# A change to a kernel

A Trainium2 kernel in Tile. Each change is traced through the code before it is run; then its result is given, and at the end why.

## The inputs

From the reference program:

~~~python
D_MODEL = 1024
BATCH = 1
SEQ = 1024
DEPTH = 1
HEAD_DIM = 64
D_MIX = D_MODEL
GM_GROUPS = 4
GM_WIDTH = GM_GROUPS * HEAD_DIM
GM_CHUNK = 128
NSA_HEADS = 8
NSA_KV_HEADS = 2
NSA_WIDTH = NSA_HEADS * HEAD_DIM
NSA_KV_WIDTH = NSA_KV_HEADS * HEAD_DIM
CMP_BLOCK = 32
CMP_STRIDE = 16
CMP_HIDDEN = 2 * HEAD_DIM
SLC_BLOCK = 64
N_SLC = 16
WINDOW = 512
Q_BLOCK = 128
N_BRANCH = 3
HG_HEADS = 4
HG_WIDTH = HG_HEADS * HEAD_DIM
HG_CHUNK = 64
N_GROUPS = 4
EXPERTS_PER_GROUP = 4
N_EXPERTS = N_GROUPS * EXPERTS_PER_GROUP
TOP_K = 2
D_EXPERT = 512
IN_SPLITS = (GM_WIDTH, GM_WIDTH, NSA_WIDTH) + (NSA_KV_WIDTH,) * 6 + (N_BRANCH * NSA_HEADS,) + (HG_WIDTH,) * 4
IN_COLS = 2 * GM_WIDTH + NSA_WIDTH + 6 * NSA_KV_WIDTH + N_BRANCH * NSA_HEADS + 4 * HG_WIDTH
DEEPNORM_ALPHA = (2.0 * DEPTH) ** 0.25
DEEPNORM_BETA = (8.0 * DEPTH) ** -0.25
LN_EPS = 1e-5
RMS_EPS = 1e-6
NEG_INF = -1e30
FORCE_SELECT = 1e4
kernel_name = 'hybrid_gmlp_nsa_hgrn2_hmoe_deepnorm'
~~~

The reference program's inputs, by name, type and shape:

~~~text
x: float32 [1, 1024, 1024]
w_in: float32 [1, 1024, 2840]
gm_v_gain: float32 [1, 256]
gm_v_bias: float32 [1, 256]
gm_w_s: float32 [1, 4, 128, 128]
gm_b_s: float32 [1, 4, 128]
cmp_pos: float32 [1, 2, 32, 64]
cmp_w1: float32 [1, 2, 2048, 128]
cmp_w2: float32 [1, 2, 128, 64]
nsa_gate_b: float32 [1, 24]
hg_lower: float32 [1, 256]
out_gain: float32 [1, 1024]
w_out: float32 [1, 1024, 1024]
ln1_g: float32 [1, 1024]
ln1_b: float32 [1, 1024]
router_group_w: float32 [1, 1024, 4]
router_group_b: float32 [1, 4]
router_expert_w: float32 [1, 1024, 16]
router_expert_b: float32 [1, 16]
exp_w_gate: float32 [1, 16, 1024, 512]
exp_w_up: float32 [1, 16, 1024, 512]
exp_w_down: float32 [1, 16, 512, 1024]
ln2_g: float32 [1, 1024]
ln2_b: float32 [1, 1024]
~~~

## The kernel

This version passes the check below. Parts that the changes do not touch are left out, as marked.

~~~python
from contextlib import ExitStack
from itertools import chain
import concourse.bass as bass
import concourse.tile as tile
from concourse import mybir
F32 = mybir.dt.float32
F32R = mybir.dt.float32r
I32 = mybir.dt.int32
AF = mybir.ActivationFunctionType
OP = mybir.AluOpType
AX = mybir.AxisListType.X
PSUM = bass.MemoryType.PSUM
DRAM = bass.MemoryType.DRAM
T = 1024
D = 1024
KD = 8
NT = 8
# ... lines 18 to 21 left out
C_GU, C_GV, C_NQ, C_KC, C_VC, C_KS, C_VS, C_KW, C_VW, C_NG, C_HQ, C_HF, C_HI, C_HG = (
    0, 256, 512, 1024, 1152, 1280, 1408, 1536, 1664, 1792, 1816, 2072, 2328, 2584)
NB = 128
ROUTE_AT = (3, *range(5, 14))
LEVELS = (64, 32, 16, 8, 4, 2, 1)
def row_bcast(ap, n):
    return bass.AP(tensor=ap.tensor, offset=ap.offset, ap=[[0, 128], [1, n]])
def f(ap):
    return ap.bitcast(F32)
class InOrder:
    def __init__(self, tc, engine):
        self.tc, self.engine = tc, engine
    def __getattr__(self, name):
        return lambda *a, **k: self.tc.keep_in_program_order(getattr(self.engine, name)(*a, **k))
class Trunk:
# ... lines 37 to 41 left out
    def split(self, hi, lo, src, hi_eng=None, lo_eng=None):
        self.high(hi, src, hi_eng)
        self.low(lo, src, hi, lo_eng)
    def high(self, hi, src, eng=None):
        A, V, G = self.engines
        if eng == "v":
            V.tensor_copy(hi, src)
        elif eng == "g":
            G.tensor_scalar(hi, src, 1.0, 0.0, OP.mult, OP.add)
        else:
            A.activation(hi, src, AF.Copy)
    def low(self, lo, src, hi, eng=None):
        A, V, G = self.engines
        (G if eng == "g" else V).tensor_tensor(lo, src, f(hi), OP.subtract)
# ... lines 56 to 91 left out
    def pool(self, ctx, name, bufs=1, **k):
        return ctx.enter_context(self.tc.tile_pool(name=name, bufs=bufs, reuse_waits="tile", **k))
    def phase1(self, ctx_nsa, ctx_q, x1d, acc):
        nc, tc, I = self.nc, self.tc, self.i
# ... lines 96 to 99 left out
        xs = [[p1.tile([128, KD, 512], F32R, name=f"x{p}{half}") for p in "hl"] for half in range(2)]
        wp = self.pool(ctx_q, "wst")
        w_in = I["w_in"][0].rearrange("(k p) c -> p k c", p=128)
        loads = [0]
        def load_w(*parts):
            n = sum(c for _, c in parts)
            wh, wl = [wp.tile([128, KD, 280], F32R, name=f"w{p}{loads[0] % 2}") for p in "hl"]
            loads[0] += 1
            for k in range(0, KD, 2):
                raw = wp.tile([128, 2, 280], F32, name="wraw", bufs=2)
# ... lines 110 to 115 left out
        def feature_major(w, col, half, tag="pj"):
# ... lines 117 to 121 left out
            q = [pool.tile([128, 512], F32R, name=f"q{p}") for p in "hl"]
# ... lines 123 to 132 left out
        def rest(wk):
# ... lines 134 to 138 left out
            self.wo = self.w_out(0, lambda: wp.tile([128, 2, 280], F32, name="wraw", bufs=2).rearrange("p a b -> p (a b)")[:, 0:512], "ggg")
# ... lines 140 to 144 left out
        with ExitStack() as ctx:
# ... lines 146 to 156 left out
            def token_major(w, c):
                wh, wl, n = w
# ... lines 159 to 179 left out
            with ExitStack() as c2:
# ... lines 181 to 195 left out
                for c in range(NT):
                    nc.vector.tensor_copy(hi[:, c], token_major(w, c)[:, :256])
                for j in range(2):
                    for hh in range(2):
                        self.hgrn(hp, fl[j, hh], hq[j, hh], hi, yc, j, hh)
                w = load_w((C_HG, 256))
                for c in range(NT):
                    nc.scalar.activation(hgt[:, c], token_major(w, c)[:, :256], AF.Copy)
                for c0, dst in ((C_GV, gv), (C_GU, gu)):
# ... lines 205 to 211 stand in the diff
            self.KCM = ns.tile([128, 2, 64], F32R, name="kcm")
            self.VCM = ns.tile([128, 2, 2, 128], F32R, name="vcm")
            gw = self.pool(ctxg, "gw")
            pos = ns.tile([128, 2, 16], F32, name="pos")
            posr = gw.tile([32, 128], F32, name="posr")
            nc.sync.dma_start(posr, I["cmp_pos"][0].rearrange("i (lp r) d -> (i lp) (r d)", r=2))
# ... lines 218 to 221 left out
            nc.gpsimd.tensor_tensor(hgt, hgt, gain[:, None, 256:512].to_broadcast([128, NT, 256]), OP.mult)
# ... lines 223 to 232 left out
            with ExitStack() as c2:
# ... lines 234 to 238 left out
                for a in (x1d, acc):
                    nc.sync.dma_start(a[T:T + 128], z[:, 0:a.shape[-1]])
                for half in range(2):
                    for t in range(2):
                        query(cw, feature_major(wq, 128 * t, half), t, half)
                    if half == 0:
                        for _ in compress:
                            pass
                        self.router(cw)
                wv, wk = load_w((C_VS, 128), (C_VW, 152)), load_w((C_KS, 128), (C_KW, 128))
# ... lines 249 to 254 stand in the diff
            for c in range(NT):
                pj = token_major(wv, c)
                self.split(self.V[:, c, :, 0:64], self.V[:, c, :, 64:128], pj[:, 0:256].rearrange("p (v d) -> p v d", d=64))
                nc.vector.tensor_tensor(self.gate[:, c], pj[:, 256:280], ngb, OP.add)
            nc.scalar.activation(self.gate, self.gate, AF.Exp, scale=-1.0)
            nc.vector.tensor_scalar(self.gate, self.gate, 1.0, None, OP.add)
            nc.vector.reciprocal(self.gate, self.gate)
            for br in range(2):
                keys(feature_major(wk, 128 * br, 0), br, 0)
            self.rest = rest(wk)
    def gmlp(self, pool, gu, gv, gain):
        nc, ps, I = self.nc, self.ps, self.i
# ... lines 267 to 280 left out
        on = pool.tile([128, 1], F32, name="on")
# ... lines 282 to 316 left out
    def compress(self, pool, feature_major, w, w1, pos, zero):
        nc, ps, I = self.nc, self.ps, self.i
# ... lines 319 to 371 left out
    def head_norm(self, pool, y, g, ss):
# ... lines 373 to 378 left out
        yv = y.rearrange("p c (e d) -> p (c e) d", d=64)
# ... lines 380 to 383 left out
    def hgrn_consts(self, hp):
        nc, I = self.nc, self.i
# ... lines 386 to 415 left out
        self.S = [[hp.tile([128, 128], F32, name=f"S{j}{p}") for p in range(2)] for j in range(2)]
# ... lines 417 to 419 left out
    def hgrn(self, hp, fl, hq, hi, yc, j, hh):
        nc, ps = self.nc, self.ps
# ... lines 422 to 464 left out
        A = hp.tile([128, 4, 2, 128], F32, name="A", bufs=1)
# ... lines 466 to 507 left out
    def phase2(self, ctx_q, x1d, acc):
        nc, I = self.nc, self.i
        with ExitStack() as ctx:
            wk = self.wk = self.pool(ctx, "att", side="right")
# ... lines 512 to 515 left out
            ys = {}
            next(self.rest)
            ahead = [self.scores(*units[0])]
            self.jobs, self.routing = 0, iter(())
            for n, (c, kv) in enumerate(units):
                if n + 1 < len(units):
                    ahead.append(self.scores(*units[n + 1]))
                if c not in ys:
                    y = ys[c] = wk.tile([128, D], F32, name="y", bufs=2)
                    nc.sync.dma_start(y[:, 0:256], self.yac[c * 128:(c + 1) * 128, 0:256])
                    nc.sync.dma_start(y[:, 768:1024], self.yac[c * 128:(c + 1) * 128, 256:512])
                self.values(c, kv, ahead[n], ys[c])
                if n == 0:
                    next(self.rest)
                    ctx_q.close()
                    wl = self.wl = self.pool(ctx, "mix")
# ... lines 532 to 538 stand in the diff
                    for _ in self.routing:
                        pass
                    self.jobs = 0
                    self.routing = self.project_out(done, ys[done], self.wo, x1d, acc)
                    if done == NT - 2:
# ... lines 544 to 551 stand in the diff
        for k in range(4):
            o = 0
            while o < D:
                r = raw()
                to = slice(o, o + r.shape[-1])
                self.nc.sync.dma_start(r, self.i["w_out"][0, 128 * (4 * half + k):128 * (4 * half + k + 1), to])
                self.split(w[0][:, k, to], w[1][:, k, to], r, None, eng[n % len(eng)])
                o, n = to.stop, n + 1
        return [[w[p][:, k] for p in range(2)] for k in range(4)]
    def scores(self, c, kv):
        nc, ps, wk = self.nc, self.ps, self.wk
# ... lines 563 to 565 left out
        for p in range(2):
            t = wk.tile([128, 4, 128], F32R, name=f"q{p}", bufs=2)
            src = self.qd[p].rearrange("(h p) t -> p h t", p=64)[:, 4 * kv:4 * kv + 4, c * 128:(c + 1) * 128]
# ... lines 569 to 572 left out
        P = [[None] * 4 for _ in range(3)]
        co = wk.tile([128, 3, 4], F32, name="co", bufs=4)
        gates = self.gate[:, c, 12 * kv:12 * kv + 12].rearrange("p (h b) -> p b h", b=3)
# ... lines 576 to 585 left out
        S = ps.tile([128, 1024], F32, name="S", bufs=2)[:, 0:256].rearrange("p (h k) -> p h k", h=4)
# ... lines 587 to 594 left out
        P[0] = pc
        weigh(0)
        for br in range(2):
# ... lines 598 to 601 left out
            for h0 in range(0, 4, per):
                S = ps.tile([128, 1024], F32, name="S", bufs=2)
# ... lines 604 to 619 left out
                        pt = self.wl.tile([128, width], F32, name="p0", bufs=5) if width == 1024 else wk.tile([128, width], F32, name="p1", bufs=6)
# ... lines 621 to 627 left out
    def values(self, c, kv, P, y):
        nc, ps, wk = self.nc, self.ps, self.wk
# ... lines 630 to 637 left out
            Tp = ps.tile([128, 4, 128], F32, name="T", bufs=3)
# ... lines 639 to 655 left out
        Tp = ps.tile([128, 4, 128], F32, name="T", bufs=3)
# ... lines 657 to 664 left out
        nc.vector.tensor_reduce(ss, sq, axis=AX, op=OP.add)
# ... lines 666 to 668 left out
        nc.vector.tensor_tensor(yo.rearrange("p (h d) -> p h d", d=64), yb, ss[:, :, None].to_broadcast([128, 4, 64]), OP.mult)
        nc.gpsimd.tensor_tensor(yo, yo, self.gainb[:, 256 * kv:256 * kv + 256], OP.mult)
    def project_out(self, c, y, wo, x1d, acc, last=False):
        nc, ps, wk, I = self.nc, self.ps, self.wl, self.i
        rows = slice(c * 128, (c + 1) * 128)
        yt = [wk.tile([128, KD, 128], F32R, name=f"yt{p}", bufs=1) for p in range(2)]
        for g in range(2):
            Tp = ps.tile([128, 4, 128], F32, name="T", bufs=3)
# ... lines 677 to 683 stand in the diff
            po = ps.tile([128, 512], F32, name="T", bufs=3)
            self.mm3(po, KD, lambda k: [yt[p][:, k] for p in range(2)], lambda k: [wo[k][p][:, s] for p in range(2)])
            nc.vector.scalar_tensor_tensor(x[:, s], x[:, s], ALPHA, po, OP.mult, OP.add)
        rs = self.deviation(wk, x)
        steps = self.choose(c, x, rs, x1d, acc, last)
        next(steps)
        self.layer_norm(x, rs, [self.lnp[:, i] for i in range(2)], eng="gggg" if last else "gg")
        return steps
    def deviation(self, pool, x, eps=LN_EPS, parts=False, bufs=2):
        A, V, G = self.engines
        st = pool.tile([128, 2, 6], F32, name="lnst", bufs=bufs)
        mv = pool.tile([128, 2], F32, name="lnmv", bufs=bufs)
        rs = pool.tile([128, 2], F32, name="lnrs", bufs=bufs)
        def first():
# ... lines 698 to 709 left out
    def layer_norm(self, x, rs, gb, eng="gg", parts=False):
        A, V, G = self.engines
        halves = [slice(2 * D // len(eng) * h, 2 * D // len(eng) * (h + 1)) for h in range(len(eng) // 2)]
        def norm(s):
            A.activation(x[:, s], x[:, s], AF.Identity, bias=rs[:, 1:2], scale=rs[:, 0:1])
        def affine(h, s):
            for i, op in enumerate((OP.mult, OP.add)):
                (V if eng[2 * h + i] == "v" else G).tensor_tensor(x[:, s], x[:, s], gb[i][:, s], op)
        if parts:
            return lambda: [norm(s) for s in halves], lambda: [affine(h, s) for h, s in enumerate(halves)]
        for h, s in enumerate(halves):
# ... lines 721 to 727 stand in the diff
        self.slot, self.eight, self.full, self.tok = t("slot", 128), t("eight", 16), t("full", 7), t("tok", NT)
        self.pow2 = t("pow2", 16)
        for e in range(16):
            G.memset(self.pow2[:, e:e + 1], float(1 << e))
        G.iota(self.slot, pattern=[[1, 128]], base=0, **io)
        G.iota(self.eight, pattern=[[8, 16]], base=0, **io)
        G.iota(self.full, pattern=[[128, 7]], base=128, **io)
        G.iota(self.tok, pattern=[[128, NT]], base=-T, channel_multiplier=1, allow_small_or_imprecise_dtypes=True)
        self.li = f(self.idx)
        G.iota(self.li, pattern=[[0, NB]], base=T, channel_multiplier=1, allow_small_or_imprecise_dtypes=True)
        self.M, self.Ms, self.seen = t("M", NT, 2, 16), t("Ms", NT, 16), t("seen", NT + 1, 16)
        G.memset(self.seen[:, 0], 0.0)
        self.before, self.lower = t("before", 128), t("lower", 4, 4)
        G.affine_select(self.before, self.ones, pattern=[[1, 128]], compare_op=OP.is_gt, fill=0.0, base=0, channel_multiplier=-1)
# ... lines 742 to 744 left out
    def router(self, tmp):
        nc, cp, ps, I = self.nc, self.cp, self.ps, self.i
        rb, lnf, wb = [tmp.tile([128, *sh], F32, name=n) for n, sh in (("rb", (20,)), ("lnf", (2, KD)), ("wb", (KD, 20)))]
        self.ones, self.wg, self.sums = [cp.tile([128, *sh], F32, name=n) for n, sh in (("ones", (128,)), ("wg", (KD, 20)), ("sums", (2, 20)))]
# ... lines 749 to 759 left out
        nc.tensor.matmul(p, self.ones, ws, start=True, stop=True)
        nc.vector.tensor_copy(self.sums[:, 0], p[:, 0])
        nc.vector.tensor_tensor(self.sums[:, 1], p[:, 1], rb, OP.add)
    def choose(self, c, x, rs, x1d, acc, last):
        nc, ps, wk, t = self.nc, self.ps, self.wl, self.rt
        V = InOrder(self.tc, nc.vector) if last else nc.vector
        xt = wk.tile([128, KD, 128], F32R, name="yt0", bufs=1)
        for g in range(2):
            Tp = ps.tile([128, 4, 128], F32, name="T", bufs=3)
            for u in range(4):
                nc.tensor.transpose(Tp[:, u], x[:, (4 * g + u) * 128:(4 * g + u + 1) * 128], self.ident)
            nc.scalar.activation(f(xt[:, 4 * g:4 * g + 4]), Tp, AF.Copy)
        yield
        pl = ps.tile([128, 20], F32, name="T", bufs=3)
        for k in range(KD):
            nc.tensor.matmul(pl, f(xt[:, k]), self.wg[:, k], start=(k == 0), stop=(k == KD - 1))
# ... lines 776 to 784 stand in the diff
        V.tensor_tensor(gt, gt, eq, OP.add)
        V.tensor_reduce(rank, gt.rearrange("p g j i -> p (g j) i"), axis=AX, op=OP.add)
        og = t("og", 4)
        V.tensor_scalar(og, rank[:, 0:4], 0.0, None, OP.is_equal)
        ranked = lambda o, n, op: V.scalar_tensor_tensor(o.rearrange("p (g j) -> p g j", j=4), rank[:, 4:20].rearrange("p (g j) -> p g j", j=4),
                                                         n, og[:, :, None].to_broadcast([128, 4, 4]), op, OP.mult)
        ranked(self.Ms[:, c], 2.0, OP.is_lt)
        for i in range(2):
# ... lines 793 to 803 stand in the diff
        G.tensor_tensor(dm, M[:, 1], M[:, 0], OP.subtract)
        G.tensor_tensor(dm, dm, L[:, 4:20], OP.mult)
        V.tensor_reduce(gm, L[:, 0:4], axis=AX, op=OP.max, negate=True)
        nc.scalar.activation(eg, L[:, 0:4], AF.Exp, bias=gm, accum_out=gs)
        yield
        V.tensor_reduce(df, dm, axis=AX, op=OP.add)
        nc.scalar.activation(df, df, AF.Exp)
        yield
        V.scalar_tensor_tensor(out, M[:, 1], df, M[:, 0], OP.mult, OP.add)
        yield
        V.tensor_scalar(w, df, ALPHA, ALPHA, OP.mult, OP.add)
        yield
        V.tensor_tensor(w, w, gs, OP.mult)
        yield
# ... lines 818 to 841 stand in the diff
        V.tensor_reduce(fl(e8), flat(me), axis=AX, op=OP.add)
        turn()
        V.tensor_tensor(mp, M, pp[:, :, None].to_broadcast([128, C, 2, 16]), OP.mult)
        V.tensor_reduce(fl(place), flat(mp), axis=AX, op=OP.add)
        turn()
        V.tensor_tensor(qk, fl(place)[:, :, None].to_broadcast([128, 2 * C, 7]), self.full[:, None].to_broadcast([128, 2 * C, 7]), OP.is_ge)
        V.tensor_reduce(fl(q), qk, axis=AX, op=OP.add)
        turn()
        p, blk, tk = t(C, 2), t(C, 2), t(C, 2)
        V.scalar_tensor_tensor(p, q, -128.0, place, OP.mult, OP.add)
        turn()
# ... lines 853 to 862 stand in the diff
            turn()
            nc.tensor.matmul(li, P, B, start=(k == 0), stop=(k == 2 * C - 1))
            if k % 2:
                yield
        V.tensor_tensor(self.idx if last else self.li, li, self.li, OP.add)
# ... lines 868 to 895 stand in the diff
                return I["exp_w_gate" if u < 4 else "exp_w_up"][0, e].rearrange("(p k) c -> p k c", k=KD)[:, u % 4 * 2:u % 4 * 2 + 2]
            return I["exp_w_down"][0, e, 128 * (u - 8):128 * (u - 7)]
        self.engines = A, V, G = [InOrder(tc, e) for e in self.engines]
        PE = InOrder(tc, nc.tensor)
        unit = lambda n: places[n % UNITS]
        def fetch(n):
            if n < N:
                src, r = source(n // 12, n % 12), raws[n % RAWS]
                nc.sync.dma_start(r.rearrange("p (k c) -> p k c", k=2) if n % 12 < 8 else r, src)
        def high(n):
            if n < N:
                A.activation(unit(n)[0], raws[n % RAWS], AF.Copy)
        def low(n):
            if n < N:
                V.tensor_tensor(unit(n)[1], raws[n % RAWS], f(unit(n)[0]), OP.subtract)
                fetch(n + RAWS)
        def gather(xg, col):
            G.indirect_dma_start(out=xg, out_offset=None, in_=x1d, in_offset=bass.IndirectOffsetOnAxis(ap=col, axis=0),
                                 bounds_check=T - 1, oob_is_err=False)
        def turn(xg, xt, gcol, e):
            def step(g):
                Tp = ps.tile([128, 4, 128], F32, name="T", bufs=2)
                for u in range(4):
                    k = 4 * g + u
                    PE.transpose(Tp[:, u], xg[:, k:k + D - KD + 1:KD], ident)
                self.split(xt[0][:, 4 * g:4 * g + 4], xt[1][:, 4 * g:4 * g + 4], Tp)
                if g:
                    V.tensor_copy(gcol, xg[:, D + e:D + e + 1])
            return [lambda: step(0), lambda: step(1)]
# ... lines 925 to 928 left out
        def wide(p, x, n, u, c=slice(0, 512)):
            for i in range(2):
                k = 2 * u + i
                s = slice(512 * i + c.start, 512 * i + c.stop)
                three(p, x, k, [w[:, s] for w in unit(n + u)], k == 0, k == KD - 1)
        class Block:
            def __init__(b, x):
                b.x = x
                b.pg = ps.tile([128, 512], F32, name="g", bufs=2)
                b.sg = ap.tile([128, 512], F32, name="sg", bufs=2)
            def silu(b):
                A.activation(b.sg, b.pg, AF.Silu)
                b.ht = [ap.tile([128, 4, 128], F32R, name=f"ht{p}", bufs=2) for p in "hl"]
            def times(b, pu, c=slice(0, 512)):
                V.tensor_tensor(b.sg[:, c], b.sg[:, c], pu, OP.mult)
            def turned(b, u0, u1):
                Tp = ps.tile([128, u1 - u0, 128], F32, name="T", bufs=2)
                for u in range(u0, u1):
                    PE.transpose(Tp[:, u - u0], b.sg[:, u * 128:(u + 1) * 128], ident)
                self.split(b.ht[0][:, u0:u1], b.ht[1][:, u0:u1], Tp)
            def outputs(b, z=None):
                b.py = [ps.tile([128, 512], F32, name="y", bufs=2) for _ in range(2)]
                b.z = z
                b.yv = z is None and ap.tile([128, D], F32, name="yv", bufs=2)
            def down(b, n, half, f0, f1):
                s = slice(512 * half, 512 * half + 512)
                for k in range(f0, f1):
                    three(b.py[half], b.ht, k, [w[:, s] for w in unit(n + 8 + k)], k == 0, k == 3)
            def out(b, half, gcol):
                s = slice(512 * half, 512 * half + 512)
                if b.z is None:
                    A.activation(b.yv[:, s], b.py[half], AF.Copy, scale=gcol)
                else:
                    V.scalar_tensor_tensor(b.z[:, s], b.py[half], gcol, b.z[:, s], OP.mult, OP.add)
        def add(b, col):
            G.indirect_dma_start(out=acc, out_offset=bass.IndirectOffsetOnAxis(ap=col, axis=0), in_=b.yv, in_offset=None, compute_op=OP.add)
        def put(z, col):
            G.indirect_dma_start(out=self.out[0], out_offset=bass.IndirectOffsetOnAxis(ap=col, axis=0), in_=z, in_offset=None,
                                 bounds_check=T - 1, oob_is_err=False)
        of = lambda n: idx[:, n:n + 1]
        def further(e, n):
            n = nc.s_assert_within(n, 0, NB - 1, skip_runtime_bounds_check_because="8 of them to an expert")
            col = ap.tile([128, 1], I32, name="ocol", bufs=1)
            V.tensor_copy(col, idx[:, bass.ds(n, 1)])
            gather(xgs[0], col)
# ... lines 974 to 982 stand in the diff
                for k in range(KD):
                    three(p, b.x, k, weights(I[name][0, e].rearrange("(p k) c -> p k c", k=KD)[:, k]), k == 0, k == KD - 1)
            b.silu()
            b.times(pu)
            b.turned(0, 4)
            b.outputs()
            for half in range(2):
                s = slice(512 * half, 512 * half + 512)
                for k in range(4):
# ... lines 992 to 1003 stand in the diff
                                    skip_runtime_bounds_check_because="at most 1024 places of an expert")
# ... lines 1005 to 1023 stand in the diff
                for n in range(n0 + AHEAD + j0, n0 + AHEAD + j1):
# ... lines 1025 to 1037 stand in the diff
                        if c is not None and 0 <= c + i < NT:
                            queue[c + i][k]()
            b0 = Block(xts[0])
            for u in range(4):
                ahead(u, u + 1)
# ... lines 1043 to 1052 stand in the diff
                tail = iter(list(todo)) if last else None
                todo = tail
                for step in turn(xgs[1], xts[1], gcols[1], e):
                    step()
                pu = [ps.tile([128, 512], F32, name="u", bufs=2) for _ in range(2)]
                b1 = Block(xts[1])
                for u in range(2):
                    wide(pu[0], b0.x, n0 + 4, u)
                if last:
                    take(1)
                for u in range(4):
# ... lines 1064 to 1069 stand in the diff
                for u in range(2, 4):
                    wide(pu[0], b0.x, n0 + 4, u)
                    if not last:
                        ahead(u + 2, u + 3)
                b0.times(pu[0])
                if last:
                    take(1)
                for u in range(4):
                    wide(pu[1], b1.x, n0 + 4, u)
# ... lines 1079 to 1100 left out
                for half in range(2):
# ... lines 1102 to 1112 left out
                    b1.out(half, gcols[1])
                    if not last:
                        ahead(10 + half, 11 + half)
                if last:
                    take(NT)
                    for step in ends[1]:
                        step()
                    put(z[1], of(8 * e + 1))
                else:
                    add(b1, of(8 * e + 8 - 7))
# ... lines 1123 to 1128 stand in the diff
                for h in range(2):
                    c = slice(256 * h, 256 * h + 256)
                    for u in range(4):
                        wide(pu[h][:, 0:256], b0.x, n0 + 4, u, c)
                        if h and u == 2:
                            b0.turned(0, 2)
                        if u % 2 == 0:
                            if last:
# ... lines 1137 to 1155 left out
                if last:
                    take(NT)
                    end = self.finish(ap, z[0], None, gb)
                    end[0]()
                    end[1]()
                    put(z[0], of(8 * e))
                else:
                    add(b0, of(8 * e))
                    ahead(10, 12)
        self.engines = nc.scalar, nc.vector, nc.gpsimd
# ... lines 1166 to 1173 stand in the diff
        def center(s):
            V.scalar_tensor_tensor(x[:, s], x[:, s], mv[:, 0:1], gb[0][:, s], OP.add if junk is not None else OP.subtract, OP.mult)
        def affine(s):
            V.scalar_tensor_tensor(x[:, s], x[:, s], mv[:, 1:2], gb[1][:, s], OP.mult, OP.add)
        def total():
            A.activation(junk, x, AF.Copy, accum_out=st[:, 0, 0:1])
            G.tensor_scalar(mv[:, 0:1], st[:, 0, 0:1], -1.0 / D, None, OP.mult)
        def squares():
            A.activation(junk, x, AF.Square, bias=mv[:, 0:1], accum_out=mv[:, 1:2])
            rsqrt(1.0 / D)
        def end():
            center(slice(0, D))
            affine(slice(0, D))
            self.nc.sync.dma_start(out, x)
        def moments():
            for g in range(2):
                V.bn_stats(st[:, g], x[:, 512 * g:512 * g + 512])
            V.bn_aggr(mv, st)
            rsqrt(1.0)
        def ends():
            for step in (center, affine):
                for h in range(2):
                    step(slice(512 * h, 512 * h + 512))
        if junk is not None:
            return total, squares, end
        return moments, ends
# ... lines 1200 to 1205 stand in the diff
            with ExitStack() as c2:
                cp = self.cp = self.pool(ctx, "const")
                setup = self.pool(c2, "setup", side="right")
                self.constants(cp, setup)
            self.mhalf = self.cp.tile([128, 1], F32, name="mhalf")
            nc.gpsimd.memset(self.mhalf, -0.5)
            self.idx = cp.tile([128, NB], I32, name="idx")
            self.more = cp.tile([128, 17], I32, name="more")
            with ExitStack() as ctx_nsa:
                ctx_q = ctx_nsa.enter_context(ExitStack())
# ... lines 1216 to 1241 left out
~~~

## The check

Each version is built for the chip and then run in the instruction-level simulator with its race detector on. The run must end, and the outputs must be finite and agree with the reference within bounds. A version can fail by a data race, a semaphore race, a deadlock, NaN or inf, wrong values, a read of memory that it has not written, or a refusal by the build. The simulator fills memory that was never written with NaN and refuses most reads of bytes that still belong to an earlier tile. Tile gives a tile its slot at its first write; tiles of one tag take their slots in the order in which the code first writes them, while other ready work may be reordered; a deadlock over slots is found when the kernel is built.

## Change 1, to the kernel above

~~~diff
--- before.py
+++ after.py
@@ -205,7 +205,7 @@
                     w = load_w((c0, 256))
                     for c in range(NT):
                         nc.scalar.activation(dst[:, c], token_major(w, c)[:, :256], AF.Copy)
-            ns = self.pool(ctx_nsa, "nsa", side="right")
+            ns = self.pool(self.ctx, "nsa", side="right")
             self.gate = ns.tile([128, NT, 24], F32, name="gate")
             ngb = ns.tile([128, 24], F32, name="ngb")
             nc.sync.dma_start(ngb, row_bcast(I["nsa_gate_b"], 24))
@@ -249,6 +249,7 @@
                 for c in range(NT):
                     nc.sync.dma_start(self.yac[c * 128:(c + 1) * 128, 0:256], gu[:, c])
             ctxg.close()
+            self.rp = self.pool(self.ctx, "route", side="right")
             ns = self.pool(ctx_nsa, "nsv", side="right")
             self.KS = [[ns.tile([128, T], F32R, name=f"ks{br}{kv}") for kv in range(2)] for br in range(2)]
             self.V = ns.tile([128, NT, 4, 128], F32R, name="v")
@@ -532,7 +533,8 @@
                     self.lnp = wl.tile([128, 2, D], F32, name="lnp")
                     nc.sync.dma_start(self.lnp[:, 0], row_bcast(I["ln1_g"], D))
                     nc.sync.dma_start(self.lnp[:, 1], row_bcast(I["ln1_b"], D))
-                    self.wo += self.w_out(1, lambda: wl.tile([128, D + 16], F32, name="x", bufs=2)[:, 0:D], "gg")
+                    xs = chain.from_iterable((wl, self.rp) for _ in range(KD))
+                    self.wo += self.w_out(1, lambda: next(xs).tile([128, D + 16], F32, name="x")[:, 0:D], "gg")
                     self.route_consts()
                 if n > 2 and (n == 3 or kv == 0):
                     done = 0 if n == 3 else c - 1
@@ -544,8 +546,18 @@
                         self.routing = chain(self.routing, self.place(0, NT - 1))
             for _ in self.routing:
                 pass
-            for _ in self.project_out(c, ys[c], self.wo, x1d, acc, True):
-                pass
+            self.first_block()
+            self.routing = self.project_out(c, ys[c], self.wo, x1d, acc, True)
+            next(self.routing)
+    def first_block(self):
+        nc, V = self.nc, self.nc.vector
+        n = self.ps.tile([128, 1024], F32, name="S", bufs=2)[:, 0:16]
+        nc.tensor.matmul(n, self.ones, self.seen[:, NT - 1], start=True, stop=True)
+        sh, first = self.rt("sh", 1), self.seen[:, NT - 1, 0:1]
+        V.tensor_scalar(sh, n[:, 0:1], -1.0 / 128, 1.0, OP.mult, OP.add)
+        V.scalar_tensor_tensor(first, sh, 0.0, first, OP.max, OP.add)
+        self.idx0 = self.rp.tile([128, 1], I32, name="idx0")
+        V.tensor_copy(self.idx0, self.li[:, 0:1])
     def w_out(self, half, raw, eng):
         w = [self.p1.tile([128, KD, 512], F32R, name=f"x{p}{half}").rearrange("p (k c) t -> p k (c t)", c=2) for p in "hl"]
         n = 0
@@ -677,7 +689,7 @@
             for u in range(4):
                 nc.tensor.transpose(Tp[:, u], y[:, (4 * g + u) * 128:(4 * g + u + 1) * 128], self.ident)
             self.split(yt[0][:, 4 * g:4 * g + 4], yt[1][:, 4 * g:4 * g + 4], Tp)
-        x = wk.tile([128, D + 16], F32, name="x", bufs=2)
+        x = self.last_x = (self.rp if c % 2 else wk).tile([128, D + 16], F32, name="x")
         nc.sync.dma_start(x[:, 0:D], I["x"][0, rows])
         for half in range(2):
             s = slice(512 * half, 512 * half + 512)
@@ -721,7 +733,7 @@
             norm(s)
             affine(h, s)
     def route_consts(self):
-        nc, wk, ps = self.nc, self.wl, self.ps
+        nc, wk = self.nc, self.rp
         G, V = nc.gpsimd, nc.vector
         t = self.rt = lambda name, *sh: wk.tile([128, *sh], F32, name=name)
         io = dict(channel_multiplier=0, allow_small_or_imprecise_dtypes=True)
@@ -776,9 +788,12 @@
         L, A = t("L", 20), t("A", 20)
         V.scalar_tensor_tensor(A, self.sums[:, 0], rs[:, 1:2], self.sums[:, 1], OP.mult, OP.add)
         V.scalar_tensor_tensor(L, pl, rs[:, 0:1], A, OP.mult, OP.add)
+        if last:
+            yield
         mine = L.rearrange("p (g j) -> p g j", j=4)[:, :, :, None].to_broadcast([128, 5, 4, 4])
         other = L.rearrange("p (g i) -> p g i", i=4)[:, :, None, :].to_broadcast([128, 5, 4, 4])
-        gt, eq, rank = t("gt", 5, 4, 4), t("eq", 5, 4, 4), t("rank", 20)
+        gt, eq = [self.room(5, 4, 4) if last else wk.tile([128, 5, 4, 4], F32, name=n) for n in ("gt", "eq")]
+        rank = t("rank", 20)
         V.tensor_tensor(eq, other, mine, OP.is_equal)
         V.tensor_tensor(gt, other, mine, OP.is_gt)
         V.tensor_tensor(eq, eq, self.lower[:, None].to_broadcast([128, 5, 4, 4]), OP.mult)
@@ -793,11 +808,31 @@
             ranked(self.M[:, c, i], float(i), OP.is_equal)
         nc.gpsimd.tensor_tensor(self.seen[:, c + 1], self.seen[:, c], self.Ms[:, c], OP.add)
         gates = self.weigh(self.M[:, c], L, x[:, D:], V, V if last else nc.gpsimd)
-        for _ in self.place(c, c + 1, gates) if last else gates:
-            pass
+        if last:
+            yield
+            yield from self.place(c, c + 1, gates)
+        else:
+            for _ in gates:
+                pass
         rows, queue = slice(c * 128, (c + 1) * 128), nc.scalar if last else nc.sync
         queue.dma_start(x1d[rows], x)
         queue.dma_start(acc[rows], x[:, 0:D])
+        if last:
+            yield from self.flags()
+    def flags(self):
+        nc, V = self.nc, InOrder(self.tc, self.nc.vector)
+        n = self.ps.tile([128, 512], F32, name="y", bufs=2)[:, 0:16]
+        nk, nb, fl2 = self.room(16, 7), self.room(16), self.room(2)
+        nc.tensor.matmul(n, self.ones, self.seen[:, NT], start=True, stop=True)
+        yield
+        V.tensor_tensor(nk, n[:, :, None].to_broadcast([128, 16, 7]), self.full[:, None].to_broadcast([128, 16, 7]), OP.is_gt)
+        V.tensor_reduce(nb, nk, axis=AX, op=OP.add)
+        V.tensor_tensor(nk[:, :, 2], nk[:, :, 0], self.pow2, OP.mult)
+        V.tensor_reduce(fl2[:, 0:1], nk[:, :, 2], axis=AX, op=OP.add)
+        V.tensor_reduce(fl2[:, 1:2], nk[:, :, 1], axis=AX, op=OP.max)
+        V.scalar_tensor_tensor(fl2[:, 0:1], fl2[:, 1:2], 65536.0, fl2[:, 0:1], OP.mult, OP.add)
+        V.tensor_copy(self.more[:, 16:17], fl2[:, 0:1])
+        V.tensor_copy(self.more[:, 0:16], nb)
     def weigh(self, M, L, out, V, G):
         nc, t = self.nc, self.rt
         gm, eg, gs, dm, df, w = t("gm", 1), t("eg", 4), t("gs", 1), t("dm", 16), t("df", 1), t("w", 1)
@@ -818,24 +853,33 @@
         V.reciprocal(w, w)
         yield
         V.tensor_scalar(out, out, w, None, OP.mult)
-    def place(self, c0, c1, gates=None):
-        nc, ps, wk, C, last = self.nc, self.ps, self.wl, c1 - c0, gates is not None
-        V, G = (InOrder(self.tc, nc.vector) if last else nc.vector), nc.gpsimd
-        turn = lambda: next(gates or iter(()), None)
-        room, used = wk.tile([128, 1024], F32, name="p0", bufs=5), [0]
+    def rooms(self, room):
+        used = [0]
         def t(*sh):
             n = 1
             for d in sh:
                 n *= d
             o, used[0] = used[0], used[0] + n
             r = room[:, o:o + n]
-            return r if len(sh) == 1 else r.rearrange("p (a b) -> p a b", b=sh[1]) if len(sh) == 2 else r.rearrange("p (a b c) -> p a b c", b=sh[1], c=sh[2])
+            for i, names in ((2, "p (a b) -> p a b"), (3, "p (a b c) -> p a b c")):
+                if len(sh) == i:
+                    r = r.rearrange(names, **dict(zip("abc", sh)))
+            return r
+        return t
+    def place(self, c0, c1, gates=None):
+        nc, ps, wk, C, last = self.nc, self.ps, self.wl, c1 - c0, gates is not None
+        V, G = (InOrder(self.tc, nc.vector) if last else nc.vector), nc.gpsimd
+        turn = lambda: next(gates or iter(()), None)
+        bank = lambda: (self.ps.tile([128, 512], F32, name="y", bufs=2) if last else ps.tile([128, 1024], F32, name="S", bufs=2))[:, 0:NB]
+        t = self.room if last else self.rooms(wk.tile([128, 1024], F32, name="p0", bufs=5))
         M, Ms, seen = self.M[:, c0:c1], self.Ms[:, c0:c1], self.seen[:, c0:c1]
         flat = lambda a: a.rearrange("p c i e -> p (c i) e")
         col = lambda a, n: a[:, :, None].to_broadcast([128, C, n])
-        pp = ps.tile([128, 1024], F32, name="S", bufs=2)[:, 0:16 * C].rearrange("p (c e) -> p c e", e=16)
+        pp = bank()[:, 0:16 * C].rearrange("p (c e) -> p c e", e=16)
         nc.tensor.matmul(pp, self.ones, seen, start=True, stop=False)
         nc.tensor.matmul(pp, self.before, Ms, start=False, stop=True)
+        if last:
+            yield
         me, e8, mp, place, qk, q = t(C, 2, 16), t(C, 2), t(C, 2, 16), t(C, 2), t(2 * C, 7), t(C, 2)
         fl = lambda a: a.rearrange("p c i -> p (c i)")
         (V if last else G).tensor_tensor(flat(me), flat(M), self.eight[:, None].to_broadcast([128, 2 * C, 16]), OP.mult)
@@ -853,10 +897,10 @@
         V.tensor_tensor(blk, q, e8, OP.add)
         V.tensor_tensor(tk, col(self.tok[:, c0:c1], 2), p, OP.subtract)
         yield
-        li = ps.tile([128, 1024], F32, name="S", bufs=2)[:, 0:NB]
+        li = bank()
         for k in range(2 * C):
             s = (slice(None), k // 2, slice(k % 2, k % 2 + 1))
-            P, B = [wk.tile([128, 128], F32, name=n, bufs=2) for n in ("hotP", "hotB")]
+            P, B = [self.hot[2 * k + i] if last else wk.tile([128, 128], F32, name=n, bufs=2) for i, n in enumerate(("hotP", "hotB"))]
             (V if last else G).tensor_scalar(P, self.slot, p[s], None, OP.is_equal)
             turn()
             V.tensor_scalar(B, self.slot, blk[s], tk[s], OP.is_equal, OP.mult)
@@ -868,28 +912,18 @@
         if last:
             for _ in gates:
                 pass
-            n, nk, nb, fl2 = ps.tile([128, 1024], F32, name="S", bufs=2)[:, 0:16], t(16, 7), t(16), t(2)
-            nc.tensor.matmul(n, self.ones, self.seen[:, NT], start=True, stop=True)
-            V.tensor_tensor(nk, n[:, :, None].to_broadcast([128, 16, 7]), self.full[:, None].to_broadcast([128, 16, 7]), OP.is_gt)
-            V.tensor_reduce(nb, nk, axis=AX, op=OP.add)
-            V.tensor_tensor(nk[:, :, 2], nk[:, :, 0], self.pow2, OP.mult)
-            V.tensor_reduce(fl2[:, 0:1], nk[:, :, 2], axis=AX, op=OP.add)
-            V.tensor_reduce(fl2[:, 1:2], nk[:, :, 1], axis=AX, op=OP.max)
-            V.scalar_tensor_tensor(fl2[:, 0:1], fl2[:, 1:2], 65536.0, fl2[:, 0:1], OP.mult, OP.add)
-            V.tensor_copy(self.more[:, 16:17], fl2[:, 0:1])
-            V.tensor_copy(self.more[:, 0:16], nb)
     def moe(self, ctx, x1d, acc):
         nc, tc, I = self.nc, self.tc, self.i
         UNITS, RAWS, AHEAD, N = 13, 11, 8, 12 * 16
+        ep = self.pool(ctx, "early", side="right")
         mp = self.pool(ctx, "moe")
-        ps = self.pool(ctx, "moeps", space=PSUM)
-        ap = self.pool(ctx, "acts", side="right")
+        ps = self.ps = self.pool(ctx, "moeps", space=PSUM)
+        ap = self.pool(ctx, "acts")
         idx, ident = self.idx, self.ident
-        places = [[mp.tile([128, 1024], F32R, name=f"w{p}{n}") for p in "hl"] for n in range(UNITS)]
-        srw, swh, swl = [mp.tile([128, 512], d, name=n) for n, d in (("sraw", F32), ("swh", F32R), ("swl", F32R))]
-        raws = [mp.tile([128, 1024], F32, name=f"raw{n}") for n in range(RAWS)]
-        xgs = [ap.tile([128, D + 16], F32, name=f"xg{b}") for b in range(2)]
-        xts = [[ap.tile([128, KD, 128], F32R, name=f"xt{p}{b}") for p in "hl"] for b in range(2)]
+        raws = [ep.tile([128, 1024], F32, name=f"raw{n}") for n in range(RAWS)]
+        xgs = [ep.tile([128, D + 16], F32, name="xg0"), self.last_x]
+        places = [[(ep if n < 3 else mp).tile([128, 1024], F32R, name=f"w{p}{n}") for p in "hl"] for n in range(UNITS)]
+        xts = [[(mp if b else ep).tile([128, KD, 128], F32R, name=f"xt{p}{b}") for p in "hl"] for b in range(2)]
         gcols = [ap.tile([128, 1], F32, name=f"gcol{b}") for b in range(3)]
         def source(e, u):
             if u < 8:
@@ -974,9 +1008,10 @@
             for step in turn(xgs[0], xts[1], gcols[1], e):
                 step()
             def weights(src):
-                nc.sync.dma_start(srw, src)
-                self.split(swh, swl, srw)
-                return swh, swl
+                raw, (wh, wl) = xgs[0][:, 0:512], [w[:, 0:512] for w in unit(12)]
+                nc.sync.dma_start(raw, src)
+                self.split(wh, wl, raw)
+                return wh, wl
             b = Block(xts[1])
             pu = ps.tile([128, 512], F32, name="u", bufs=2)
             for p, name in ((b.pg, "exp_w_gate"), (pu, "exp_w_up")):
@@ -992,12 +1027,51 @@
                     three(b.py[half], b.ht, k, weights(I["exp_w_down"][0, e, 128 * k:128 * k + 128, s]), k == 0, k == 3)
                 b.out(half, gcols[1])
             add(b, col)
-        for xg in xgs:
-            G.memset(xg, 0.0)
+        G.memset(xgs[0], 0.0)
         for n in range(RAWS):
             fetch(n)
-        bits = nc.values_load(self.more[0:1, 16:17], min_val=0, max_val=(1 << 17) - 1,
-                              skip_runtime_bounds_check_because="17 flags")
+        gather(xgs[0], self.idx0)
+        self.room = self.rooms(ap.tile([128, D], F32, name="yv", bufs=2))
+        hot = ap.tile([128, 512], F32, name="sg", bufs=2)
+        self.hot = [hot[:, 128 * i:128 * i + 128] for i in range(4)]
+        high(0)
+        high(1)
+        low(0)
+        steps = turn(xgs[0], xts[0], gcols[0], 0)
+        steps[0]()
+        next(self.routing)
+        steps[1]()
+        b0 = Block(xts[0])
+        for u in range(4):
+            high(u + 2)
+            low(u + 1)
+            wide(b0.pg, b0.x, 0, u)
+            next(self.routing)
+        b0.silu()
+        pu = ps.tile([128, 512], F32, name="u", bufs=2)
+        for u in range(4):
+            high(u + 6)
+            low(u + 5)
+            wide(pu, b0.x, 4, u)
+            next(self.routing, None)
+        gather(xgs[1], of(1))
+        gather(xgs[0], of(8))
+        b0.times(pu)
+        b0.turned(0, 4)
+        for _ in self.routing:
+            pass
+        high(10)
+        low(9)
+        high(11)
+        low(10)
+        low(11)
+        b0.outputs()
+        for half in range(2):
+            b0.down(0, half, 0, 4)
+            b0.out(half, gcols[0])
+        add(b0, self.idx0)
+        loads, (bits,) = nc.values_load_multi_w_load_instructions(self.more[0:1, 16:17], min_val=0, max_val=(1 << 17) - 1,
+                                                                  skip_runtime_bounds_check_because="17 flags")
         with tc.If((bits >> 16) != 0):
             for i in range(16):
                 nb = nc.values_load(self.more[0:1, i:i + 1], min_val=0, max_val=7,
@@ -1005,19 +1079,48 @@
                 with tc.If(nb > 1):
                     with tc.For_i(1, nb, 1) as it:
                         further(i, it + (8 * i + 1))
-        gather(xgs[0], of(0))
-        for n in range(5):
-            high(n)
-        for n in range(4):
-            low(n)
-        gather(xgs[1], of(1))
-        for step in turn(xgs[0], xts[0], gcols[0], 0):
-            step()
-        gather(xgs[0], of(8))
-        for n in range(4, AHEAD):
-            high(n + 1)
-            low(n)
-        for e in range(16):
+            gather(xgs[0], of(8))
+        high(12)
+        steps = turn(xgs[0], xts[0], gcols[2], 1)
+        def ahead(j0, j1):
+            for n in range(AHEAD + j0, AHEAD + j1):
+                high(n + 1)
+                low(n)
+        with tc.If((bits & 1) != 0) as cond:
+            for step in turn(xgs[1], xts[1], gcols[1], 0):
+                step()
+            b1 = Block(xts[1])
+            for u in range(4):
+                wide(b1.pg, b1.x, 0, u)
+                if u == 1:
+                    gather(xgs[1], of(9))
+                    ahead(4, 5)
+            b1.silu()
+            pu = ps.tile([128, 512], F32, name="u", bufs=2)
+            for u in range(4):
+                ahead(5 + u, 6 + u)
+                wide(pu, b1.x, 4, u)
+                if u == 1:
+                    steps[0]()
+            b1.times(pu)
+            steps[1]()
+            gather(xgs[0], of(16))
+            b1.turned(0, 4)
+            b1.outputs()
+            for half in range(2):
+                b1.down(0, half, 0, 4)
+                b1.out(half, gcols[1])
+                ahead(9 + half, 10 + half)
+            ahead(11, 12)
+            add(b1, of(1))
+        with cond.Else():
+            gather(xgs[1], of(9))
+            ahead(4, 6)
+            for step in steps:
+                step()
+            gather(xgs[0], of(16))
+            ahead(6, 12)
+        for e in range(1, 16):
             n0, last = 12 * e, e == 15
             gcol = gcols[2 * (e % 2)]
             def ahead(j0, j1):
@@ -1025,13 +1128,18 @@
                     high(n + 1)
                     low(n)
             if last:
-                gb = [ap.tile([128, D], F32, name="yv", bufs=2) for _ in range(2)]
-                queue, z = [], raws[8:10]
-                todo = iter(range(-2, NT))
+                spare = [raws[n % RAWS] for n in range(N - RAWS, N)]
+                gb, mine = spare[0:2], spare[2:]
+                for t, n in zip(gb, ("ln2_g", "ln2_b")):
+                    nc.sync.dma_start(t, row_bcast(I[n], D))
+                z = [ap.tile([128, D], F32, name="yv", bufs=2) for _ in range(2)]
+                queue, todo = [], iter(range(-2, NT))
             def load():
                 for c in range(NT):
-                    nc.sync.dma_start(raws[c], acc[c * 128:(c + 1) * 128])
-                    queue.append(self.finish(mp, raws[c], xgs[0][:, 0:D], gb, self.out[0, c * 128:(c + 1) * 128]))
+                    nc.sync.dma_start(mine[c], acc[c * 128:(c + 1) * 128])
+                    queue.append(self.finish(mp, mine[c], xgs[0][:, 0:D], gb, self.out[0, c * 128:(c + 1) * 128]))
+            def rows(i):
+                G.indirect_dma_start(out=z[i], out_offset=None, in_=acc, in_offset=bass.IndirectOffsetOnAxis(ap=of(8 * e + i), axis=0))
             def take(n):
                 for c in [next(todo, None) for _ in range(n)]:
                     for k, i in ((2, 0), (1, 1), (0, 2)):
@@ -1043,10 +1151,6 @@
                 wide(b0.pg, b0.x, n0, u)
             b0.silu()
             if last:
-                for t, n in zip(gb, ("ln2_g", "ln2_b")):
-                    nc.sync.dma_start(t, row_bcast(I[n], D))
-                for i in range(2):
-                    G.indirect_dma_start(out=z[i], out_offset=None, in_=acc, in_offset=bass.IndirectOffsetOnAxis(ap=of(8 * e + i), axis=0))
                 load()
             steps = [] if last else turn(xgs[0], xts[0], gcols[2 * ((e + 1) % 2)], e + 1)
             with tc.If(((bits >> e) & 1) != 0) as cond:
@@ -1064,6 +1168,7 @@
                     wide(b1.pg, b1.x, n0, u)
                     if u % 2 and last:
                         take(1)
+                        rows(u // 2)
                 b1.silu()
                 if not last:
                     gather(xgs[1], of(8 * e + 9))
@@ -1123,6 +1228,7 @@
             with cond.Else():
                 if last:
                     todo = iter(range(-2, NT))
+                    rows(0)
                 else:
                     gather(xgs[1], of(8 * e + 9))
                 pu = [ps.tile([128, 512], F32, name="u", bufs=2) for _ in range(2)]
@@ -1166,8 +1272,8 @@
     def finish(self, pool, x, junk, gb, out=None):
         A, V, G = self.engines
         eps = LN_EPS / ALPHA ** 2
-        st = pool.tile([128, 2, 6], F32, name="lnst", bufs=10)
-        mv = pool.tile([128, 2], F32, name="lnmv", bufs=10)
+        st = pool.tile([128, 2, 6], F32, name="lnst", bufs=4)
+        mv = pool.tile([128, 2], F32, name="lnmv", bufs=4)
         def rsqrt(scale):
             G.tensor_scalar(mv[:, 1:2], mv[:, 1:2], scale, eps, OP.mult, OP.add)
             self.rsqrt(mv[:, 1:2], mv[:, 1:2])
@@ -1200,6 +1306,7 @@
     def build(self):
         nc = self.nc
         with ExitStack() as ctx:
+            self.ctx = ctx
             dr = ctx.enter_context(self.tc.tile_pool(name="dram", bufs=1, space=DRAM))
             x1d = dr.tile([T + 128, D + 16], F32, name="x1d")
             acc = dr.tile([T + 128, D], F32, name="acc")
~~~

### Trace

1. Hunks in order.
- `nsa` pool moves to `self.ctx`; new pool `route` (right side, `self.ctx`).
- `w_out(1)` staging alternates tag `x` between `wl` and `rp`, one slot each.
- `phase2` end: `first_block`, then one `next` of the last routing generator.
- `first_block`: PSUM `S`, `sh`, `seen[:, 7, 0]`, `idx0`.
- `project_out`: `x` from `rp` for odd `c`, kept as `last_x`.
- `route_consts`: tiles in `rp`.
- `choose`: two new yields; `gt`, `eq` from `room`; `flags` split off on PSUM `y`.
- `rooms`, `place`: PSUM `y`, `room`, `hot` when last.
- `moe`: pool `early`; `xgs[1] = last_x`; `sraw`, `swh`, `swl` gone.
- `further`: scratch is `xgs[0][:, 0:512]` and `unit(12)`.
- Expert 0 unrolled before the loop, which starts at `e = 1`.
- Last expert: `gb`, `mine` from `raws`; `z` from `yv`; `rows` inside both branches.
- `finish`: `lnst`, `lnmv` from `bufs=10` to `bufs=4`.
- `build`: `self.ctx`.

2. Does the resumed generator touch closed pools? In `phase2` it runs through `pl`, `A`, `L` and stops at the new yield, so the old PSUM tile `pl` is consumed there. Afterwards `gt`, `eq` use `self.room`, `rank`, `og` and `weigh` use `rt` (pool `rp`), `bank` reads `self.ps`, reassigned to `moeps`. For `c = 7`, `x` is in `rp`. `wl` is used only where `last` is false.

3. Yield count in `moe`. Call 1 ends after `gates = ...`; call 2 after the `pp` matmuls; call 3 after `tk`; call 4 at `k = 1`; call 5 writes `idx`, drains the gates, issues `dma_start(x1d[rows], x)` and `acc[rows]`, and stops after the `flags` matmul. Those are the five `next` calls without default (1 + 4). Call 6 finishes `flags` under `next(..., None)`. So `gather(xgs[1], of(1))`, which overwrites `last_x`, is written after both stores of `x`, and Tile orders that write after the reads.

4. `first_block`. With `n` tokens of expert 0 in chunks 0 to 6, `sh = 1 - n/128`; for `n = 100`, each partition adds 0.21875, the sum adds 28, and chunk 7's places start at 128, block 1. For `n = 140`, `max(sh, 0)` is 0. `place(0, 7)` reads `seen[:, 0:7]` only and is drained first. `seen[:, 8]` is formed in call 1, after the shift, so flag 0 (`n > 128`) is set exactly when block 1 holds a token. `idx0` converts float `li[:, 0]` to int32 before the in-place write of `idx`; it names rows of chunks 0 to 6 or rows past `T - 1`, which the bounds check skips over a zeroed `xgs[0]`. The PSUM read is on VectorE with one PSUM input.

5. `room` holds 80 + 80 + 90 + 130 = 380 of 1024 columns. `hot[2*k + i]` runs 0 to 3. Tag `y` (2 slots): `pp`, `li`, `n`, `py[0]`, `py[1]`; each predecessor is read by VectorE lines written before the tile two places later. PSUM: `T`, `g`, `u`, `y` at two banks each make 8. `hot` and `b0.sg`, `room` and `b0.yv` each fill a two-slot tag without a third claimant.

6. Weight ring, `UNITS = 13`, `RAWS = 11`. `low(0)` precedes `wide(.., 0, 0)`; `low(4)` precedes unit 4's use; `low(8..11)` precede `down`. `further` scribbles on unit 12 and `high(12)` follows; `xgs[0]` is regathered inside that `If`. In the `bits & 1` branch `ahead(4, 5)` writes unit 0 (`high(13)`) at `u = 1`, after its read at `u = 0`; `ahead(8, 9)` writes unit 4 at `u = 3`, read at `u = 0`; `ahead(9..12)` writes units 5, 6, 7 while `down` reads 8 to 11. Both branches end at `high(20)`, `low(19)`; `e = 1` continues with `n = 20`. `gcols[2]`, `of(9)` and `of(16)` match what `e = 1` reads.

7. Last expert. `spare` is `raws[5..10, 0..4]` for `n = 181..191`. At entry `low(187)` is done, so `gb` (181, 182) is free; `load()` follows `low(188..191)`, so `mine[0..7]` (183 to 190) are free. `rows(0)` stands in both branches, `rows(1)` only where `z[1]` is used; the lines that build `ends` are left out.

8. SBUF in `moe`, bytes per partition: `early` 45056 + 4160 + 24576 + 8192 = 81984; `moe` 81920 + 8192 + 384 = 90496; `acts` 20992; `route` about 8160; `nsa` 3552; visible constants 2464. Sum 207648 against about 212,800, leaving about 5,200 for constants whose lines are left out. The total cannot be closed; no overflow follows from the printed lines.

9. `finish` slots. `load()` runs before `with tc.If(((bits >> e) & 1) != 0)` and calls `self.finish(mp, ...)` eight times: eight `lnst` and eight `lnmv` tiles, now over 4 slots each. Within one path `take` runs `end(c)`, `squares(c+1)`, `total(c+2)`: `c = -2` writes `st0`, `mv0`; `c = 0` ends chunk 0 and writes `mv2`; `c = 2` writes `mv4`. Three `mv` tiles are live at once on a straight path, which 4 would cover. Is the path straight? The `If` branch drains `todo` with `take(NT)`; the `Else` branch sets `todo = iter(range(-2, NT))` and drains it again through the same `queue` closures, hence the same tiles. A tile's release depends on all its accessors, and each branch is scheduled as one unit. `st0` and `mv0` have accessors in `Else`, so their slots are still held when the `If` branch reaches `total` of chunk 4, the first write of `st4`. Slots 0 to 3 belong to chunks 0 to 3; their release needs `Else` instructions, which come after the `If` branch that cannot complete. The passing count of 10 covers all eight at once, which agrees with this reading; 4 does not.

10. Weighing. Steps 2 to 7 close on printed lines, but for the lines that build `ends` in step 7. Step 8 is near the limit but open; the first write of `z` inside a branch is a lesser unknown. Step 9 is independent of data and schedule: eight tiles whose lives span both branches compete for four slots, and such a cycle is found when the kernel is built, before any simulated access. The forecast is a slot deadlock on `lnst`/`lnmv` in pool `moe`, with a refusal for space as the second possibility.

Verdict before the run: it deadlocks (chance of passing: 24 in 100).

### Result

The version deadlocked.

~~~text
DeadlockException: Deadlock detected!
Tile lnst_17798 (needed by I-17955, InstActivation from kernel.py::35) is waiting for a slot of tag 'lnst' (without tag= or offset=, a tile's tag is its name) of pool 'moe' (bufs=4); all of that tag's slots are held by lnst_17786, lnst_17789, lnst_17792, lnst_17795.
If the tiles on a line above must be live at the same time, raise bufs= for their tag or give some of them another tag.
  line 1345, in kernel: with tile.TileContext(nc, schedule_with_timeline_sim=True) as tc:
~~~

## Trying a fix

Step 9 found it: lnst_17786, 17789, 17792 and 17795 are chunks 0 to 3; lnst_17798, wanted by InstActivation I-17955, is chunk 4's. Eight slots are needed at least; `bufs=10` restores the passing count, lnmv included, and also covers further finishes in left-out lines.

~~~diff
--- before.py
+++ after.py
@@ -1273,6 +1273,6 @@
         A, V, G = self.engines
         eps = LN_EPS / ALPHA ** 2
-        st = pool.tile([128, 2, 6], F32, name="lnst", bufs=4)
-        mv = pool.tile([128, 2], F32, name="lnmv", bufs=4)
+        st = pool.tile([128, 2, 6], F32, name="lnst", bufs=10)
+        mv = pool.tile([128, 2], F32, name="lnmv", bufs=10)
         def rsqrt(scale):
             G.tensor_scalar(mv[:, 1:2], mv[:, 1:2], scale, eps, OP.mult, OP.add)
~~~

All eight statistics tiles of each tag get their own slots, so no slot must be released by `Else` before the `If` branch can end. At 64 and 32 bytes a slot, six more of each add 576 bytes to `moe` and likely as many to `acts`, 1152 against the about 5,200 that step 8 leaves for unprinted constants. An overflow, or a fault that the deadlock hid, is the remaining risk, and the smaller one. Chance of passing: 77 in 100.

The patched version passed the check.

The pass confirms that ten slots each for `lnst` and `lnmv` end the deadlock and fit in SBUF; nothing was run on a chip. The patch cures the fault for the check and gives up only the change's saving of slot space. The finishes in left-out lines, and their share of `acts`, were guessed. No run tested eight slots, nor the `lnmv` line alone. Building the `finish` steps anew in each branch, so that each branch has its own tiles, would be another place to mend; no run tried it.

## Why change 1 failed

The rule is that tiles of one tag that are live together need that many slots, and a tile is released only after its last accessor in the code. Both branches of `tc.If(((bits >> e) & 1) != 0)` drain the same `queue` closures, so a tile written in the first branch still has accessors in `Else`. The code had this two-branch use before the change, and `bufs=10` protected it.

On a chip. The build stops while the instructions are being ordered, so no program exists and nothing reaches a chip.

The trace in hindsight. Step 9 decided it, and the run of the patched version bears it out. Step 8's sum recounts to 207648 with about 5,200 left, but it rested on left-out constants. The patched version carries more `lnst` and `lnmv` space in `moe` (960 bytes per partition against 384, at the 96 bytes per pair that step 8 counts) and builds, so the space doubt, ranked second in step 10, is settled as no fault. The doubt about `z` first written inside a branch is settled for the check only. Step 7 leaned on left-out lines for `ends`, as it stated. The message names `lnst` alone; a shortage of `lnmv` by itself is not run. Step 5's "without a third claimant" holds only up to the first `If`: `Block(xts[1])` and its `outputs()` claim `sg` and `yv` again. Those claims stand after the last uses of `hot` and `room` in the code, so no fault follows from them.

To carry over. When a change lowers `bufs` for a tag or adds uses of its tiles, count the tiles made before an `If` and used in both of its branches as live together, not by their overlap along one path.
